# A change to a kernel

A Trainium2 kernel in Tile. Each change is traced through the code before it is run; then its result is given, and at the end why.

## The inputs

From the reference program:

~~~python
D_MODEL = 1024
BATCH = 1
SEQ = 256
DEPTH = 2
CTX_LEN = 256
GRID_W = 64
Q_BLOCK = 128
ROPE_THETA = 10000.0
NORM_EPS = 1e-6
HY_WIDTH = D_MODEL // 4
HY_SHORT = 3
HY_EMB = 33
HY_FILTER_HIDDEN = 64
HY_FAST_DECAY = 0.3
HY_SLOW_DECAY = 1.5
HY_DECAY_TARGET = 1e-2
DIFF_HEADS = 4
DIFF_WIDTH = D_MODEL // 4
DIFF_V_DIM = DIFF_WIDTH // DIFF_HEADS
DIFF_QK_DIM = DIFF_V_DIM // 2
GQA_HEAD_DIM = 64
GQA_WIDTH = D_MODEL // 2
GQA_HEADS = GQA_WIDTH // GQA_HEAD_DIM
GQA_KV_HEADS = GQA_HEADS // 4
GQA_REP = GQA_HEADS // GQA_KV_HEADS
MIX_WIDTH = HY_WIDTH + DIFF_WIDTH + GQA_WIDTH
OFF_DQ = 3 * HY_WIDTH
OFF_DK = OFF_DQ + 2 * DIFF_HEADS * DIFF_QK_DIM
OFF_DV = OFF_DK + 2 * DIFF_HEADS * DIFF_QK_DIM
OFF_GQ = OFF_DV + DIFF_WIDTH
OFF_GK = OFF_GQ + GQA_WIDTH
OFF_GV = OFF_GK + GQA_KV_HEADS * GQA_HEAD_DIM
IN_COLS = OFF_GV + GQA_KV_HEADS * GQA_HEAD_DIM
IN_SPLITS = [OFF_DQ, OFF_DK, OFF_DV, OFF_GQ, OFF_GK, OFF_GV]
D_FF = 256 * math.ceil(8 * D_MODEL / 3 / 256)
~~~

The reference program's inputs, by name, type and shape:

~~~text
x: float32 [1, 256, 1024]
c: float32 [1, 1024]
ctx: float32 [1, 256, 1024]
c_ctx: float32 [1024]
w_ada: float32 [2, 1024, 6144]
b_ada: float32 [2, 6144]
g_mix: float32 [2, 1024]
g_ffn: float32 [2, 1024]
w_in: float32 [2, 1024, 2304]
w_out: float32 [2, 1024, 1024]
hy_conv_w: float32 [2, 3, 768]
hy_conv_b: float32 [2, 768]
hy_w1: float32 [2, 33, 64]
hy_b1: float32 [2, 64]
hy_w2: float32 [2, 64, 64]
hy_b2: float32 [2, 64]
hy_w3: float32 [2, 64, 512]
hy_freq: float32 [2, 64]
hy_skip: float32 [2, 256]
diff_lq1: float32 [2, 32]
diff_lk1: float32 [2, 32]
diff_lq2: float32 [2, 32]
diff_lk2: float32 [2, 32]
diff_subln: float32 [2, 64]
gqa_qnorm: float32 [2, 64]
gqa_knorm: float32 [2, 64]
ffn_wg: float32 [1, 1024, 2816]
ffn_wu: float32 [1, 1024, 2816]
ffn_wd: float32 [1, 2816, 1024]
moe_router: float32 [1, 1024, 8]
moe_wg: float32 [1, 8, 1024, 3584]
moe_wu: float32 [1, 8, 1024, 3584]
moe_wd: float32 [1, 8, 3584, 1024]
g_final: float32 [1024]
~~~

## The kernel

This version passes the check below. Parts that the changes do not touch are left out, as marked.

~~~python
import math
from contextlib import ExitStack
import numpy as np
import concourse.bass as bass
import concourse.tile as tile
from concourse import mybir
from concourse._compat import with_exitstack
F32 = mybir.dt.float32
F32R = mybir.dt.float32r
I32 = mybir.dt.int32
AF = mybir.ActivationFunctionType
OP = mybir.AluOpType
AX = mybir.AxisListType
PSUM = bass.MemoryType.PSUM
D = 1024
KC = D // 128
SEQ = 256
DEPTH = 2
HY = 256
DFF = 2816
NE = 8
DFFE = 3584
EPS = 1e-6
DH, DQK, DV = 4, 32, 64
GH, GKV, GD = 8, 2, 64
OFF_DQ, OFF_DK, OFF_DV, OFF_GQ, OFF_GK = 768, 1024, 1280, 1536, 2048
R_CW, R_CB, R_SKIP, R_SUB, R_B1, R_B2, R_FREQ, R_GM, R_GF, R_BA = 0, 18, 24, 26, 27, 28, 29, 30, 38, 46
R_ALL = 94
MAGIC = 12582912.0
TWO_PI_HI = 6.28125
# ... lines 31 to 43 stand in the diff
    V, S, G, PE = nc.vector, nc.scalar, nc.gpsimd, nc.tensor
    def show(name, ap):
        if dbg is not None and name in dbg:
            nc.sync.dma_start(dbg[name], ap)
    def show4(name, aps):
        if dbg is not None and name in dbg:
            for t, ap in enumerate(aps):
                nc.sync.dma_start(dbg[name][:, t], ap)
    dr = ctx.enter_context(tc.tile_pool(name="spill", bufs=1, space=bass.MemoryType.DRAM))
    kq = ctx.enter_context(tc.tile_pool(name="keep", bufs=1))
    pa = ExitStack()
    kp = pa.enter_context(tc.tile_pool(name="consts", bufs=1))
    psum = pa.enter_context(tc.tile_pool(name="psum", bufs=2, space=PSUM))
    def bank(group, dt=F32):
        return psum.tile([128, 512], dt, name="ps" + group, tag=group, bufs=4 if group == "a" else 2)
    def run(g):
        for _ in g:
            pass
    def merge(*streams):
        done = [0] * len(streams)
        while True:
            left = [(done[j] / n, j) for j, (_, n) in enumerate(streams) if done[j] < n]
            if not left:
                break
            j = min(left)[1]
            next(streams[j][0], None)
            done[j] += 1
        for g, _ in streams:
# ... lines 72 to 75 left out
    def fr(ap):
        return ap.bitcast(F32)
# ... lines 78 to 84 left out
    identr = kq.tile([128, 128], F32R, name="identr")
    V.tensor_copy(identr, kc1[:, 0:128])
    nhalf = kq.tile([128, 16], F32, name="nhalf")
    V.memset(nhalf, -0.5)
    cst = kp.tile([128, KC, 32], F32, name="cst")
    V.memset(cst, 0.0)
    rT, gn, lam = [], [], []
    for i in range(DEPTH):
        rT.append(kp.tile([128, 128], F32, name=f"rT{i}"))
        ps = bank("t")
        PE.transpose(ps[:, 0:128], rows[:, i], ident)
# ... lines 96 to 100 left out
    def head_params():
        nc.sync.dma_start(vecs, I["p_vecs"].rearrange("(o l) c -> o l c", o=1).to_broadcast([128, 2, 256]))
        nc.sync.dma_start(rope, I["k_rope"].rearrange("(t p) c -> p t c", p=128))
        for i in range(DEPTH):
            V.tensor_scalar(vecs[:, i, 0:64], vecs[:, i, 0:64], -GD ** -0.5, None, op0=OP.mult)
            gn.append(vecs[:, i, 0:128].rearrange("p (a d) -> p a d", a=2))
            lam.append(kp.tile([128, 1], F32, name=f"lam{i}"))
# ... lines 108 to 116 left out
    def filters():
        with tc.tile_pool(name="flt", bufs=1) as fp:
# ... lines 119 to 132 left out
            for j in range(4):
# ... lines 134 to 136 left out
                S.activation(t[:, 0], raw, AF.Copy)
                G.tensor_sub(t[:, 1], raw, fr(t[:, 0]))
                dft.append(t)
                yield
            a = feat
            for w, r in ((w1.rearrange("k l n -> k (l n)"), R_B1), (w2, R_B2)):
                ps = bank("s")
                PE.matmul(ps[:, 0:256], w, a, start=True, stop=True)
                y = fp.tile([128, 256], F32, name="y", tag="hh")
                k = fp.tile([128, 256], F32, name="k", tag="hl")
# ... lines 147 to 149 left out
                G.tensor_scalar(k, k, MAGIC, None, op0=OP.subtract)
# ... lines 151 to 156 left out
            for i in range(DEPTH):
                o = slice(64 * i, 64 * i + 64)
                hd = []
                for t in range(2):
                    ps = bank("s")
                    PE.matmul(ps, a[o, 128 * t:128 * t + 128], w3[o], start=True, stop=True)
                    hd.append(fp.tile([128, 512], F32, name="hd", tag="hd", bufs=2))
                    V.tensor_mul(hd[t], ps, dec[:, t])
                    yield
                Hf[i] = dr.tile([128, 2, 2, 256], F32, name=f"hf{i}")
                for j in range(2):
# ... lines 168 to 173 left out
                    hh = fp.tile([128, 2, 256], F32R, name="hh", tag="hh")
                    hl = fp.tile([128, 2, 256], F32R, name="hl", tag="hl")
# ... lines 176 to 189 left out
    wp = pa.enter_context(tc.tile_pool(name="w", bufs=2))
    wk = pa.enter_context(tc.tile_pool(name="wk", bufs=2))
    up = pa.enter_context(tc.tile_pool(name="up", bufs=1))
    def wraw(src, a, b, pool=None, bufs=3):
        raw = (pool or wp).tile([128, a, b], F32, name="raw", tag="raw", bufs=bufs)
        nc.sync.dma_start(raw, src)
        return raw
    def wload(src, a, b, raw=None):
        raw = wraw(src, a, b) if raw is None else raw
        hi = wp.tile([128, a, b], F32R, name="whi", tag="whi")
        lo = wp.tile([128, a, b], F32R, name="wlo", tag="wlo")
# ... lines 201 to 203 left out
    def rows_k(w, c0, n, k0=0, k1=KC):
        return w[128 * k0:128 * k1, c0:c0 + n].rearrange("(k p) n -> p k n", p=128)
    def mm3(ps, l, r, first, last):
        PE.matmul(ps, l[0], r[0], start=first, stop=False)
        PE.matmul(ps, l[0], r[1], start=False, stop=False)
        PE.matmul(ps, l[1], r[0], start=False, stop=last)
    held, ada_tag = {}, ["t"]
# ... lines 211 to 225 left out
    def ada_cols(i, v, r=None, *pool, hbs=(0, 1)):
        yield from ada_part(i, v, *pool, hbs=hbs)
        adp = held.pop((i, v)) if 1 in hbs else held[i, v]
        ps = bank("t")
        k0, k1 = 4 * hbs[0], 4 * hbs[-1] + 4
# ... lines 231 to 252 left out
    def ada_sum(i, v, n, then, *args):
        acc = [wk.tile([128, D], F32, name="acc", tag="aTl" if s else "aTh") for s in range(n)]
        for k in range(KC):
            for hb in range(2):
                sl = slice(512 * hb, 512 * hb + 512)
                raw = wk.tile([128, 512], F32, name="raw", tag="t2k", bufs=4)
                c0 = D * v + 512 * hb
# ... lines 260 to 269 left out
    def sum_cols(i, v, acc, ones, r=None):
        n = len(acc)
        ps = bank("t")
# ... lines 273 to 293 left out
    def load_x(s):
        xs = [wk.tile([128, D], F32, name="xn", tag="aTl" if s else "aTh") for _ in range(2)]
# ... lines 296 to 298 left out
    def normed(H, s, xs=None):
        ss = wk.tile([128, 2, 2], F32, name="ss", tag="ss", bufs=2)
        rs = wk.tile([128, 2], F32, name="rs", tag="rs", bufs=2)
        if xs is None:
            srcs = H[2 * s:2 * s + 2]
            xs = [wk.tile([128, D], F32, name="xn", tag="aTl" if s else "aTh") for _ in range(2)]
        else:
            srcs = xs
        for hb in range(2):
            for t in range(2):
                sq = wk.tile([128, 512], F32, name="sq", tag="e", bufs=5)
# ... lines 310 to 317 left out
        ps = bank("ts"[k2 % 2])
# ... lines 319 to 333 left out
        for s, xs in enumerate(xss):
            for k2 in range(KC // 2):
                modulate(s, turn_x(xs, k2), k2, col_a, col_b, uh, ul)
    def xblock(u, w, c0, n, tiles, take, pst=None, done=0):
# ... lines 338 to 340 left out
        for k0 in range(done, KC, kc):
            hi, lo = wload(rows_k(w, c0, n, k0, k0 + kc), kc, n)
# ... lines 343 to 365 left out
    def evac(dst, src):
        evac_n[0] += 1
        if evac_n[0] % 2:
            S.activation(dst, src, AF.Copy)
        else:
            V.tensor_copy(dst, src)
# ... lines 372 to 383 left out
        ps = bank("t")
        for c in range(nk):
            PE.transpose(ps[:, 128 * c:128 * c + 128], a[:, 128 * c:128 * c + 128], ident)
        at = half_of("aTh")
# ... lines 388 to 403 left out
    def mixer(i, u, streams, pools, begun, first, extra):
# ... lines 405 to 408 left out
        def take_dqk(t, ps):
# ... lines 410 to 424 left out
            for g in range(0 if isq else 2, 4):
# ... lines 426 to 428 left out
                dst = (qT if g < 2 else kT)[:, 4 * (g % 2):4 * (g % 2) + 4, 128 * t:128 * t + 128]
# ... lines 430 to 497 left out
        def head_norm(src, nh, t, j):
            sq = wk.tile([128, nh, GD], F32, name="hsq", tag="t2k", bufs=4)
            ss = wk.tile([128, nh], F32, name="hss", tag=f"hss{j}", bufs=2)
# ... lines 501 to 512 left out
        def take_gq(g):
            def take(t, ps):
                r = head_norm(ps[:, 0:256].rearrange("p (h d) -> p h d", d=GD), 4, t, 0)
                st = wk.tile([128, 4, 2, GD], F32R, name="gst", tag="e", bufs=5)
                S.activation(st[:, :, 0], r, AF.Copy)
                V.tensor_sub(st[:, :, 1], r, fr(st[:, :, 0]))
                sf = st.rearrange("p h a d -> p h (a d)")
                ps = bank("t", F32R)
                for m in range(4):
                    PE.transpose(ps[:, 128 * m:128 * m + 128], sf[:, m], identr)
                evac(qg[0][:, 4 * g:4 * g + 4, 128 * t:128 * t + 128], fr(ps).rearrange("p (m q) -> p m q", q=128))
# ... lines 524 to 552 left out
        def hy_blocks():
            for grp in (2, 1, 0):
                pst = [bank("a") for _ in range(2)]
                for k0 in (0, 4):
                    hi, lo = wload(rows_k(w, 256 * grp, 256, k0, k0 + 4), 4, 256)
# ... lines 558 to 577 left out
        qg.append(ap_.tile([128, GH, ntok], F32R, name="qg", tag="X1"))
# ... lines 579 to 649 left out
                    t = [wk.tile([128, streams, 256], F32, name="pt", tag="t2k", bufs=4) for _ in range(2)]
# ... lines 651 to 674 left out
        def diff_norm():
            on = wk.tile([128, 4, 256], F32, name="on", tag="st", bufs=1)
            for t in range(nq):
                p3 = od[:, t].rearrange("p (h d) -> p h d", d=64)
                sq = wk.tile([128, DH, 64], F32, name="dsq", tag="t2k", bufs=4)
                ss = wk.tile([128, DH], F32, name="dss", tag="dss", bufs=2)
# ... lines 681 to 702 left out
    def project(y, w, nq, gate, H):
        for hb in range(2):
            pst = [bank("a") for _ in range(nq)]
            order = (4, 6, 2, 0)
            for k0 in order:
                hi, lo = wload(rows_k(w, 512 * hb, 512, k0, k0 + 2), 2, 512)
# ... lines 709 to 722 left out
    def dense_ffn(u, gate, H, ap_):
        FT = DFF // 128
        half = FT // 2
        for fh in range(2):
            hh = ap_.tile([128, half, 512], F32R, name="hh", tag="hh")
            hl = ap_.tile([128, half, 512], F32R, name="hl", tag="hl")
            for f0 in range(0, half, 2):
                nf = min(2, half - f0)
                c0 = 128 * (fh * half + f0)
                kc = 1024 // (128 * nf)
                pst = [(bank("a"), bank("a")) for _ in range(nf)]
                for k0 in range(0, KC, kc):
                    ws = [wload(rows_k(I[n][0], c0, 128 * nf, k0, k0 + kc), kc, 128 * nf)
                          for n in ("ffn_wg", "ffn_wu")]
                    for j in range(nf):
                        cs = slice(128 * j, 128 * j + 128)
                        for ps, w in zip(pst[j], ws):
                            for k in range(kc):
                                mm3(ps, (w[0][:, k, cs], w[1][:, k, cs]), (u[0][:, k0 + k], u[1][:, k0 + k]),
                                    k0 + k == 0, k0 + k == KC - 1)
                        yield
                for j in range(nf):
                    pg, pu = pst[j]
                    sg = wk.tile([128, 512], F32, name="sg", tag="t2k", bufs=4)
                    S.activation(sg, pg, AF.Silu)
                    V.tensor_mul(sg, sg, pu)
                    S.activation(hh[:, f0 + j], sg, AF.Copy)
                    V.tensor_sub(hl[:, f0 + j], sg, fr(hh[:, f0 + j]))
            for hb in range(2):
                pst = [bank(g) for g in "stst"]
                for f0 in range(0, half, 2):
                    nf = min(2, half - f0)
                    r0 = 128 * (fh * half + f0)
                    hi, lo = wload(I["ffn_wd"][0][r0:r0 + 128 * nf, 512 * hb:512 * hb + 512]
                                   .rearrange("(k p) n -> p k n", p=128), nf, 512)
                    for t in range(4):
                        tk = slice(128 * t, 128 * t + 128)
                        for j in range(nf):
                            mm3(pst[t], (hh[:, f0 + j, tk], hl[:, f0 + j, tk]), (hi[:, j], lo[:, j]),
                                f0 + j == 0, f0 + j == half - 1)
                    yield
                for t in range(4):
                    residual(pst[t], t, hb, gate[t // 2], H)
    def new_u():
        uh = up.tile([128, KC, 512], F32R, name="uh", tag="uh")
        ul = up.tile([128, KC, 512], F32R, name="ul", tag="ul")
        return uh, ul
    def gates(i, v, n, pool):
        gts = [pool.tile([128, D], F32, name="gt", tag=f"gt{s}") for s in range(n)]
# ... lines 772 to 774 left out
    def begin():
        pst = {t: bank("a") for t in range(4)}
        def products(ts, ws):
            for t in ts:
                tk = slice(128 * t, 128 * t + 128)
                for k in range(4):
                    hi, lo = [x[:, k % 2] for x in ws[k // 2]]
                    mm3(pst[t], (u[0][:, k, tk], u[1][:, k, tk]), (hi, lo), k == 0, False)
        ET = mybir.EngineType
        with tc.tile_pool(name="start", bufs=1) as stp, tc.manual_schedule(
                engines={ET.PE, ET.Activation, ET.DVE, ET.SP}):
# ... lines 786 to 795 left out
            raws = [wraw(rows_k(I["w_in"][0], OFF_DQ, 512, k0, k0 + 2), 2, 512) for k0 in (0, 2)]
# ... lines 797 to 812 left out
    H = hp = None
    for i in range(DEPTH):
        last = i == DEPTH - 1
        n = 1 if last else 2
        u = new_u()
        if H is None:
            begun = begin()
        else:
            norm_T(cols[i, 1], cols[i, 0], *u, [normed(H, s) for s in range(2)])
        show(f"u{i}", fr(u[0]))
        with ExitStack() as mx:
            def pools(name):
                return mx.enter_context(tc.tile_pool(name=f"{name}{i}", bufs=1))
            y = mixer(i, u, n, pools, begun if i == 0 else None, ((filters(), 18),) if i == 0 else (),
                      () if last else ((ada_cols(i, 3), AP + 1),
                                       (chain(ada_cols(i, 4, R_GF), ada_part(i, 2)), 2 * AP + 1)))
        if H is None:
            hp = ctx.enter_context(tc.tile_pool(name="res", bufs=1, side="right"))
            H = []
            for j, nm in enumerate(("x", "ctx")):
                h = hp.tile([128, 2, D], F32, name="H", tag=f"H{j}")
                S.dma_start(h, I[nm].rearrange("o (t p) d -> p (o t) d", p=128))
                H += [h[:, 0], h[:, 1]]
        with tc.tile_pool(name=f"prj{i}", bufs=1) as gp:
            gt = [held.pop((i, 2))] if last else gates(i, 2, n, gp)
            run(project(y, I["w_out"][i], 2 * n, gt, H))
        show4(f"h{i}", H)
        if not last:
            u = new_u()
            norm_T(cols[i, 4], cols[i, 3], *u, [normed(H, s) for s in range(2)])
            with tc.tile_pool(name="ffn", bufs=1) as fp:
                gt = [fp.tile([128, D], F32, name="gt", tag=f"gt{s}") for s in range(n)]
                for v in (2, 5):
                    held[i + 1, v] = wk.tile([128, D], F32, name="adp", tag="adp", bufs=2)
                ones = fp.tile([128, 128], F32, name="ones")
                G.memset(ones, 1.0)
                merge((dense_ffn(u, gt, H, fp), 2 * (21 + 12)),
                      (chain(ada_sum(i, 5, 2, sum_rows, ones, gt),
                             ada_sum(i + 1, 0, 2, sum_cols, ones), ada_sum(i + 1, 1, 2, sum_cols, ones, R_GM),
                             ada_sum(i + 1, 3, 1, sum_cols, ones), ada_sum(i + 1, 4, 1, sum_cols, ones, R_GF),
                             ada_sum(i + 1, 2, 1, sum_rows, ones, [held[i + 1, 2]]),
                             ada_sum(i + 1, 5, 1, sum_rows, ones, [held[i + 1, 5]])), 7 * (2 * KC + 1)))
            show4("hffn", H)
    i = DEPTH - 1
# ... lines 857 to 862 stand in the diff
    gtf = mr.tile([128, D], F32, name="gtf")
    with tc.tile_pool(name="route", bufs=1) as rp:
        krow = rp.tile([128, 392], F32, name="krow")
        S.dma_start(krow, I["k_row"].to_broadcast([128, 392]))
        jlt = krow[:, 0:64].rearrange("p (e j) -> p e j", j=8)
        rr = krow[:, 64:128].rearrange("p (r e) -> p r e", e=8)
        ee = krow[:, 128:192].rearrange("p (r e) -> p r e", e=8)
        capr = krow[:, 192:200]
        slot = krow[:, 200:392]
        ones = rp.tile([128, 128], F32, name="ones")
# ... lines 873 to 875 left out
        rw = rp.tile([128, KC, NE], F32, name="rw")
        S.dma_start(rw, I["moe_router"][0].rearrange("(k p) e -> p k e", p=128))
        rws = rp.tile([128, KC, 2, NE], F32R, name="rws")
        V.tensor_copy(rws[:, :, 0], rw)
        V.tensor_sub(rws[:, :, 1], rw, fr(rws[:, :, 0]))
        ps = bank("t")
        for k in range(KC):
            for a in range(2):
                PE.matmul(ps[0:16, 0:256], rws[:, k].rearrange("p a e -> p (a e)"), u[a][:, k, 0:256],
                          start=(k == 0 and a == 0), stop=(k == KC - 1 and a == 1))
        lt = rp.tile([16, 256], F32, name="lt")
        V.tensor_copy(lt, ps[0:16, 0:256])
        ps = bank("t")
        for t in range(2):
            PE.transpose(ps[:, 16 * t:16 * t + 16], lt[:, 128 * t:128 * t + 128], ident[0:16, 0:16])
        lp = rp.tile([128, 2, 2, NE], F32, name="lp")
        V.tensor_copy(lp.rearrange("p t a e -> p (t a e)"), ps[:, 0:32])
        lg = rp.tile([128, 2, NE], F32, name="lg")
        V.tensor_add(lg, lp[:, :, 0], lp[:, :, 1])
        S.activation(gtf, held.pop((i, 5)), AF.Copy)
        utok = [mr.tile([128, 2, D], F32R, name="utok", tag="hA", bufs=2), hp.tile([128, 2, D], F32R, name="utok", tag="H1")]
        for a in range(2):
            for t in range(2):
                for kh in range(2):
                    ps = bank("s", F32R)
                    for k in range(4):
                        PE.transpose(ps[:, 128 * k:128 * k + 128], u[a][:, 4 * kh + k, 128 * t:128 * t + 128], identr)
                    S.activation(utok[a][:, t, 512 * kh:512 * kh + 512], fr(ps), AF.Copy)
        def place(val, n, name):
            sh = [128, n, NE, NE]
            a = val[:, :, None, :].to_broadcast(sh)
            b = val[:, :, :, None].to_broadcast(sh)
            gt1 = rp.tile(sh, F32, name=name + "_gt")
            eq1 = rp.tile(sh, F32, name=name + "_eq")
            pl = rp.tile([128, n, NE], F32, name=name + "_pl")
            V.tensor_tensor(gt1, a, b, op=OP.is_gt)
            V.tensor_tensor(eq1, a, b, op=OP.is_equal)
            V.tensor_mul(eq1, eq1, jlt[:, None].to_broadcast(sh))
# ... lines 914 to 916 left out
        mask = rp.tile([128, 2, NE], F32, name="mask")
        V.tensor_scalar(mask, place(lg, 2, "l"), 2.0, None, op0=OP.is_lt)
        lm = rp.tile([128, 2], F32, name="lm")
        V.reduce_max(lm, lg, axis=AX.X)
        ge = rp.tile([128, 2, NE], F32, name="ge")
        V.tensor_sub(ge, lg, lm[:, :, None].to_broadcast([128, 2, NE]))
# ... lines 923 to 925 left out
        V.reduce_sum(gs, ge, axis=AX.X)
        V.reciprocal(gs, gs)
        gates_e = mr.tile([128, 2, NE], F32, name="gates_e")
        V.tensor_mul(gates_e, ge, gs[:, :, None].to_broadcast([128, 2, NE]))
        pc = bank("t")
        PE.matmul(pc[:, 0:8], ones, mask[:, 0], start=True, stop=False)
        PE.matmul(pc[:, 0:8], ones, mask[:, 1], start=False, stop=True)
        PE.matmul(pc[:, 8:16], tri, mask[:, 0], start=True, stop=True)
        PE.matmul(pc[:, 16:24], ones, mask[:, 0], start=True, stop=False)
        PE.matmul(pc[:, 16:24], tri, mask[:, 1], start=False, stop=True)
        cnt = rp.tile([128, 1, NE], F32, name="cnt")
        V.tensor_copy(cnt[:, 0], pc[:, 0:8])
        pos = rp.tile([128, 2, NE], F32, name="pos")
        V.scalar_tensor_tensor(pos, mask, -1000.0, pc[:, 8:24].rearrange("p (t e) -> p t e", e=8), op0=OP.mult,
                               op1=OP.add)
        perm = rp.tile([128, NE, NE], F32, name="perm")
        V.tensor_tensor(perm, place(cnt, 1, "c")[:, 0, None, :].to_broadcast([128, NE, NE]), rr, op=OP.is_equal)
        def permuted(val, n, dst):
            sh = [128, n, NE, NE]
            tmp = rp.tile(sh, F32, name="ptmp", bufs=2)
            V.tensor_mul(tmp, val[:, :, None, :].to_broadcast(sh), perm[:, None].to_broadcast(sh))
            V.reduce_sum(dst, tmp, axis=AX.X)
        cs = rp.tile([128, 1, NE], F32, name="cs")
        permuted(cnt, 1, cs)
        ov = rp.tile([128, NE], F32, name="ov")
        V.tensor_tensor(ov, cs[:, 0], capr, op=OP.is_gt)
        ctl = rp.tile([128, 9], F32, name="ctl")
        V.reduce_sum(ctl[:, 8:9], ov, axis=AX.X)
        et = rp.tile([128, NE, NE], F32, name="et")
        V.tensor_mul(et, perm, ee)
        V.reduce_sum(ctl[:, 0:8], et, axis=AX.X)
        ctli = mr.tile([128, 9], I32, name="ctli")
        V.tensor_copy(ctli, ctl)
        posr = rp.tile([128, 2, NE], F32, name="posr")
# ... lines 960 to 966 stand in the diff
                V.tensor_scalar(pick[:, t, c0:c0 + w], slot[:, b:b + w], posr[:, t, r:r + 1], None, op0=OP.is_equal)
    show("um", fr(utok[0]))
    show("gates", gates_e)
    pa.close()
    ids = {}
    def ex(r):
        if r not in ids:
            v = nc.values_load(ctli[0:1, r:r + 1], engines=[mybir.EngineType.SP], min_val=0, max_val=NE - 1)
            ids[r] = bass.ds(v, 1)
        return ids[r]
    pm = ctx.enter_context(ExitStack())
    rawp = pm.enter_context(tc.tile_pool(name="raws", bufs=RAW))
# ... lines 979 to 993 stand in the diff
    def mload(src, a, b):
        return split_w(load_raw(src, a, b), a, b)
    def wblock(w, e, r0, nr, c0, ncol):
        src = w[0][e, r0:r0 + nr, c0:c0 + ncol]
        return src.rearrange("o (k p) n -> p (o k) n", p=128)
# ... lines 999 to 1007 stand in the diff
    def drive(rounds):
        flat = [(n, s) for n, rnd in enumerate(rounds) for s in rnd]
        raws, tiles, ahead = {}, {}, [0, 0]
        def load(upto):
            while ahead[0] < min(upto, len(flat)):
                raws[ahead[0]] = load_raw(flat[ahead[0]][1][1](), *flat[ahead[0]][1][2])
                ahead[0] += 1
        def split(rnd):
            while ahead[1] < len(flat) and flat[ahead[1]][0] <= rnd:
                s = flat[ahead[1]][1]
                load(ahead[1] + 1)
                raw = raws.pop(ahead[1])
                tiles[ahead[1]] = (raw,) + (split_w(raw, *s[2]) if s[3] else ())
                ahead[1] += 1
        load(RAW)
        first_tokens()
        split(0)
        n = 0
        with tc.manual_schedule(engines={mybir.EngineType.PE}):
            for r, rnd in enumerate(rounds):
                split(r + 1)
                for i, s in enumerate(rnd):
                    if s[3]:
                        s[3](tiles[n + i])
                for i, s in enumerate(rnd):
                    if s[4]:
                        s[4](tiles[n + i])
                    tiles.pop(n + i)
                n += len(rnd)
                load(n + RAW)
                for fn, args in due.pop(now[0], []):
                    fn(*args)
                now[0] += 1
                if r == len(rounds) - 3:
                    fin.append(Final())
            while due:
# ... lines 1044 to 1102 stand in the diff
                        cs = slice(512 * h, 512 * h + 512)
# ... lines 1104 to 1129 stand in the diff
            if j == 0:
# ... lines 1131 to 1161 stand in the diff
                    src = hB[r, fb][:, c:c + 2]
                    S.activation(s[:, 0], src, AF.Copy)
# ... lines 1164 to 1222 stand in the diff
        g = gates_r[:, t, r:r + 1]
        if not fin:
            V.scalar_tensor_tensor(sl, o, g, sl, op0=OP.mult, op1=OP.add)
        else:
            with tc.issue_after(newest[0].ins):
# ... lines 1228 to 1244 stand in the diff
                V.tensor_add(o, o, part)
            S.activation(self.sq, o, AF.Square, accum_out=self.ss[:, t, hb:hb + 1])
            (V if hb else G).tensor_mul(o, o, self.gf[:, 512 * hb:512 * hb + 512])
            if hb == 1:
                o, ss = self.o[t], self.ss[:, t]
                V.tensor_add(ss[:, 2:3], ss[:, 0:1], ss[:, 1:2])
                V.tensor_scalar(ss[:, 2:3], ss[:, 2:3], 1.0 / D, EPS, op0=OP.mult, op1=OP.add)
                G.tensor_tensor(ss[:, 2:3], ss[:, 2:3], nhalf[:, 0:1], op=OP.pow)
                if t == 0:
                    V.tensor_scalar(o, o, ss[:, 2:3], None, op0=OP.mult)
                else:
# ... lines 1256 to 1271 stand in the diff
                nc.sync.dma_start(raw, ud[a][:, 4 * kh:4 * kh + 4])
# ... lines 1273 to 1283 stand in the diff
                        wt = mload(wblock(w, es, 512 * kh, 512, 256 * fb, 256), 4, 256)
                        for j in range(2):
                            cs_ = slice(128 * j, 128 * j + 128)
                            for k in range(4):
                                kk = 4 * kh + k
                                mm3(ps[j], (wt[0][:, k, cs_], wt[1][:, k, cs_]), (uT[0][:, kk], uT[1][:, kk]),
                                    kk == 0, kk == KC - 1)
                    for j in range(2):
                        sj = sg[:, 256 * j:256 * j + 256]
                        if a == 0:
                            S.activation(sj, ps[j], AF.Silu)
                        else:
                            V.tensor_mul(sj, sj, ps[j])
                            S.activation(hh[:, j], sj, AF.Copy)
                            V.tensor_sub(hl[:, j], sj, fr(hh[:, j]))
                for j in range(2):
                    wd = mload(wblock(WD, es, 256 * fb + 128 * j, 128, 0, D), 1, D)
                    for t in range(2):
                        tk = slice(128 * t, 128 * t + 128)
                        for hb in range(2):
                            hs = slice(512 * hb, 512 * hb + 512)
                            mm3(d[t][hb], (hh[:, j, tk], hl[:, j, tk]), (wd[0][:, 0, hs], wd[1][:, 0, hs]),
                                fb == 0 and j == 0, fb == DFFE // 256 - 1 and j == 1)
            for t in range(2):
                for hb in range(2):
                    sl = acc[0][:, t, 512 * hb:512 * hb + 512]
# ... lines 1310 to 1314 left out
def constants():
# ... lines 1316 to 1326 left out
    for hd in (DQK, GD):
        m = hd // 4
# ... lines 1329 to 1346 left out
    e, j = np.meshgrid(np.arange(NE), np.arange(NE), indexing="ij")
    k["k_row"] = np.concatenate([(j < e).ravel(), e.ravel(), j.ravel(), CAPS,
# ... lines 1349 to 1351 left out
def packed(a):
    rows = np.zeros((DEPTH, 128, 128), np.float32)
    for r, n in ((R_CW, "hy_conv_w"), (R_CB, "hy_conv_b"), (R_SKIP, "hy_skip"), (R_GM, "g_mix"), (R_GF, "g_ffn"),
                 (R_BA, "b_ada")):
        v = np.asarray(a[n]).reshape(DEPTH, -1, 128)
        rows[:, r:r + v.shape[1]] = v
# ... lines 1358 to 1367 left out
def kernel(**inputs):
# ... lines 1369 to 1371 left out
    arrays, I = {}, {}
# ... lines 1373 to 1375 left out
    for n, a in data.items():
        arrays[f"in_{n}_dram"] = a
        I[n] = nc.dram_tensor(f"in_{n}_dram", a.shape, mybir.dt.from_np(a.dtype), kind="ExternalInput").ap()
    out = nc.dram_tensor("out_0_dram", (1, SEQ, D), F32, kind="ExternalOutput").ap()
# ... lines 1380 to 1383 left out
~~~

## The check

Each version is built for the chip and then run in the instruction-level simulator with its race detector on. The run must end, and the outputs must be finite and agree with the reference within bounds. A version can fail by a data race, a semaphore race, a deadlock, NaN or inf, wrong values, a read of memory that it has not written, or a refusal by the build. The simulator fills memory that was never written with NaN and refuses most reads of bytes that still belong to an earlier tile. Tile gives a tile its slot at its first write; tiles of one tag take their slots in the order in which the code first writes them, while other ready work may be reordered; a deadlock over slots is found when the kernel is built. The race detector takes semaphore waits and drains, with what follows from them, as order. Queue order serves between TensorE's matmuls and transposes, except in the row-tile case below; on another engine it does not order a compute instruction's write after an earlier compute instruction's read, whatever the distance. It also counts as data races, when nothing orders them, two engines on one PSUM bank and 32-partition quadrant, reads included; two matmuls from different row tiles of one tiling mode into one bank and quadrant; and two Pool instructions in which different Q7 cores both read or both write the same 16 partitions, the cores being counted from each operand's start partition. A wait on an engine's compute instruction covers its earlier compute instructions. Most reads of SBUF or PSUM bytes last written under another tensor's name are refused, padding included.

## Change 1, to the kernel above

~~~diff
--- before.py
+++ after.py
@@ -31,13 +31,13 @@
 TWO_PI_MID = float(np.float32(2 * math.pi - 6.28125))
 TWO_PI_LO = float(np.float32(2 * math.pi - 6.28125 - np.float64(np.float32(2 * math.pi - 6.28125))))
 PI_SAFE = 3.1415925
-CAPS = [192, 160, 128, 128, 64, 64, 64, 32]
-COLS = [(0, 0, 0, "B"), (128, 1, 0, "B"), (256, 2, 0, "B"), (384, 3, 0, "B"), (512, 0, 128, "A"), (576, 4, 0, "A"),
-        (640, 5, 0, "A"), (704, 6, 0, "A"), (768, 1, 128, "C"), (800, 7, 0, "C")]
+CAPS = [192, 160, 96, 96, 64, 64, 64, 32]
+COLS = [(0, 0, 0, "B"), (128, 1, 0, "B"), (256, 0, 128, "A"), (320, 4, 0, "A"), (384, 5, 0, "A"), (448, 6, 0, "A"),
+        (512, 1, 128, "C"), (544, 2, 0, "C"), (576, 2, 32, "C"), (608, 2, 64, "C"), (640, 3, 0, "C"), (672, 3, 32, "C"),
+        (704, 3, 64, "C"), (736, 7, 0, "C")]
 WIDE = {"B": 128, "A": 64, "C": 32}
-RAW = 11
+RAW = 14
 UPS = [(0, 1024), (1024, 1024), (2048, 1024), (3072, 512)]
-COST = {"B": 1.39, "A": 0.87, "C": 0.44}
 @with_exitstack
 def trunk(ctx: ExitStack, tc: tile.TileContext, I, out, dbg=None):
     nc = tc.nc
@@ -857,6 +857,9 @@
     u = new_u()
     norm_T(cols[i, 4], cols[i, 3], *u, [normed(H, 0)])
     ud = [dr.tile([128, KC, 256], F32, name=f"ud{a}") for a in range(2)]
+    hd = dr.tile([128, 2, D], F32, name="hd")
+    for t in range(2):
+        S.dma_start(hd[:, t], H[t])
     for a in range(2):
         S.dma_start(ud[a], fr(u[a][:, :, 0:256]))
     mr = ctx.enter_context(tc.tile_pool(name="moer", bufs=1, side="right"))
@@ -960,7 +963,7 @@
         permuted(pos, 2, posr)
         gates_r = mr.tile([128, 2, NE], F32, name="gates_r")
         permuted(gates_e, 2, gates_r)
-        pick = mr.tile([128, 2, 832], F32R, name="pick")
+        pick = mr.tile([128, 2, 768], F32R, name="pick")
         for c0, r, b, kind in COLS:
             w = WIDE[kind]
             for t in range(2):
@@ -979,15 +982,15 @@
     mp = pm.enter_context(tc.tile_pool(name="moe", bufs=1))
     mps = pm.enter_context(tc.tile_pool(name="mps", bufs=4, space=PSUM))
     def mbank(tag, dt=F32):
-        return mps.tile([128, 512], dt, name="m" + tag, tag=tag, bufs={"b": 5, "a": 2, "q": 1}[tag])
+        return mps.tile([128, 512], dt, name="m" + tag, tag=tag, bufs={"b": 3, "a": 3, "q": 2}[tag])
     def load_raw(src, a, b):
         raw = rawp.tile([128, a, b], F32, name="raw", tag="raw")
         nc.sync.dma_start(raw, src)
         return raw
     newest = [None]
     def split_w(raw, a, b):
-        hi = mp.tile([128, a, b], F32R, name="whi", tag="whi", bufs=4)
-        lo = mp.tile([128, a, b], F32R, name="wlo", tag="wlo", bufs=4)
+        hi = mp.tile([128, a, b], F32R, name="whi", tag="whi", bufs=3)
+        lo = mp.tile([128, a, b], F32R, name="wlo", tag="wlo", bufs=3)
         S.activation(hi, raw, AF.Copy)
         newest[0] = V.tensor_sub(lo, raw, fr(hi))
         return hi, lo
@@ -999,9 +1002,14 @@
     WG, WU, WD = I["moe_wg"], I["moe_wu"], I["moe_wd"]
     NF = DFFE // 128
     xs, acc = {}, []
-    colof = {(kind, r): c0 for c0, r, _, kind in COLS}
-    parts = {r: [k for k in "BAC" if (k, r) in colof] for r in range(NE)}
-    hB, hA, half = {}, {}, {}
+    units = {r: [] for r in range(NE)}
+    for c0, r, _, kind in COLS:
+        u = units[r]
+        if kind == "C" and u and u[-1][0] == "C" and len(u[-1]) == 2:
+            u[-1] += (c0,)
+        else:
+            u.append((kind, c0))
+    hB, hF, half = {}, {}, {}
     now, due = [0], {}
     def after(n, fn, *args):
         due.setdefault(now[0] + n, []).append((fn, args))
@@ -1044,59 +1052,59 @@
                 now[0] = min(due)
                 for fn, args in due.pop(now[0]):
                     fn(*args)
-    def beside(main, others):
-        mean = (sum(s[0] for s in main) + sum(s[0] for s in others)) / (len(main) + len(others))
-        out, owed, j = [], 0.0, 0
-        for n in range(0, len(main), 2):
-            rnd = main[n:n + 2]
-            owed += sum(s[0] - mean for s in rnd)
-            left = len(main) - 60 - n
-            while j < len(others) and (owed >= 0 or len(others) - j > 2 * left):
-                owed -= mean - others[j][0]
-                rnd.append(others[j])
-                j += 1
-            out.append(rnd)
+    def beside(main, others, tail):
+        out, j, n = [], 0, len(main) // 2
+        for i in range(n):
+            upto = (i + 1) * (len(others) - tail) // n
+            out.append(main[2 * i:2 * i + 2] + others[j:upto])
+            j = upto
+        while j < len(others):
+            out.append(others[j:j + 4])
+            j += 4
         return out
-    def gather(tiles):
-        c0 = colof[tiles[0]]
-        whole = tiles[0][0] != "B"
-        n = sum(WIDE[t[0]] for t in tiles)
-        for t in tiles:
-            w = WIDE[t[0]]
-            xs[t] = mp.tile([128, KC, w], F32, name="xA", tag="x" + t[0], bufs={"A": 4, "C": 2}[t[0]]) if whole else mp.tile(
-                [128, KC, 2, w], F32R, name="xB", tag="xB", bufs=4)
+    def weave(*streams):
+        out, done = [], [0] * len(streams)
+        total = [sum(map(len, g)) for g in streams]
+        while any(streams):
+            j = min((done[j] / total[j], j) for j in range(len(streams)) if streams[j])[1]
+            g = streams[j].pop(0)
+            done[j] += len(g)
+            out += g
+        return out
+    def gather(c0, n, dst):
         for k in range(KC):
             ps = mbank("b")
             for a in range(2):
-                o = ps[:, 0:n] if whole else ps[:, n * a:n * a + n]
+                o = ps[:, n * a:n * a + n] if len(dst) > 1 else ps[:, 0:n]
                 for t in range(2):
                     PE.matmul(o, utok[a][:, t, 128 * k:128 * k + 128], pick[:, t, c0:c0 + n],
-                              start=(t == 0 and not (whole and a)), stop=(t == 1 and not (whole and not a)))
-            for t in tiles:
-                w, j = WIDE[t[0]], colof[t] - c0
-                if whole:
-                    evac(xs[t][:, k], ps[:, j:j + w])
-                else:
-                    evac(xs[t][:, k], ps.rearrange("p (a s) -> p a s", a=2)[:, :, j:j + w])
-    def mm_few(o, n, x, w, first, last):
-        s = x.shape[1]
-        for h in range(128 // s):
-            PE.matmul(o[s * h:s * h + s, 0:n], x, w[:, n * h:n * h + n], start=first, stop=last,
-                      tile_position=(0, s * h), skip_group_check=True)
+                              start=(t == 0 and (len(dst) > 1 or a == 0)), stop=(t == 1 and (len(dst) > 1 or a == 1)))
+            if len(dst) > 1:
+                for j, x in enumerate(dst):
+                    evac(x[:, k], ps.rearrange("p (a s) -> p a s", a=2)[:, :, 128 * j:128 * j + 128])
+            else:
+                evac(dst[0][:, k], ps[:, 0:n])
+    def mm_few(o, n, xs_, w, first, last):
+        for j, x in enumerate(xs_):
+            s = x.shape[1]
+            for h in range(128 // s):
+                PE.matmul(o[s * h:s * h + s, n * j:n * j + n], x, w[:, n * h:n * h + n], start=first, stop=last,
+                          tile_position=(0, s * h), skip_group_check=True)
     def products(r, dense, few, load, shape):
-        fns = [fn if any(k in parts[r] for k in ks) else None for fn, ks in ((dense, "B"), (few, "AC"))]
-        return sum(COST[k] for k in parts[r]), load, shape, *fns
+        fns = [fn if any((u[0] == "B") == (fn is dense) for u in units[r]) else None for fn in (dense, few)]
+        return r, load, shape, *fns
     def up(r, fb):
         bk = {}
         c0, width = UPS[fb]
         kn = 1024 // width
-        ring = "b" if "B" in parts[r] else "a"
+        ring = "b" if units[r][0][0] == "B" else "a"
         def step(j, k0):
             first, last = k0 == 0, k0 + kn == KC
             def dense(wt):
+                u = units[r][0]
                 if first:
-                    bk["B"] = [mbank(ring) for _ in range(width // 512)]
-                x, o = xs["B", r], bk["B"]
+                    bk[u] = [mbank(ring) for _ in range(width // 512)]
+                x, o = xs[u], bk[u]
                 for i in range(kn):
                     k = k0 + i
                     for h, oh in enumerate(o):
@@ -1104,26 +1112,26 @@
                         mm3(oh, (x[:, k, 0], x[:, k, 1]), (wt[1][:, i, cs], wt[2][:, i, cs]), first and i == 0,
                             last and i == kn - 1)
                 if last:
-                    after(0, activate, "B", r, fb, j, o)
+                    activate(u, r, fb, j, o)
             def few(wt):
-                kind = parts[r][-1]
-                if first:
-                    bk[kind] = [mbank(ring)]
-                x, o = xs[kind, r], bk[kind]
-                for i in range(kn):
-                    mm_few(o[0], width * WIDE[kind] // 128, x[:, k0 + i], wt[0][:, i], first and i == 0,
-                           last and i == kn - 1)
-                if last:
-                    after(0, activate, kind, r, fb, j, o)
+                for u in units[r]:
+                    if u[0] != "B":
+                        if first:
+                            bk[u] = [mbank(ring)]
+                        for i in range(kn):
+                            mm_few(bk[u][0], width * WIDE[u[0]] // 128, [x[:, k0 + i] for x in xs[u]], wt[0][:, i],
+                                   first and i == 0, last and i == kn - 1)
+                        if last:
+                            activate(u, r, fb, j, bk[u])
             return products(r, dense, few, lambda: wblock((WG, WU)[j], ex(r), 128 * k0, 128 * kn, c0, width),
                             (kn, width))
-        return [step(j, k0) for j in range(2) for k0 in range(0, KC, kn)]
-    def activate(kind, r, fb, j, o):
-        w = UPS[fb][1] * WIDE[kind] // 128
+        return [[step(j, k0) for j in range(2) for k0 in range(0, KC, kn)]]
+    def activate(u, r, fb, j, o):
+        w = UPS[fb][1] * WIDE[u[0]] // 128 * (len(u) - 1)
         if j == 0:
-            half[kind, r] = mp.tile([128, 1024], F32, name="sgB", tag="big", bufs=3) if kind == "B" else mp.tile(
-                [128, 512], F32, name="sgA", tag="sgA", bufs=2)
-        sg = half[kind, r]
+            n = 8 * WIDE[u[0]] * (len(u) - 1)
+            half[u] = mp.tile([128, n], F32, name="sg", tag={1024: "big", 512: "sgA", 256: "sgC"}[n], bufs=3)
+        sg = half[u]
         for h, oh in enumerate(o):
             n = min(512, w - 512 * h)
             s = sg[:, 512 * h:512 * h + n]
@@ -1131,31 +1139,35 @@
                 S.activation(s, oh[:, 0:n], AF.Silu)
             else:
                 V.tensor_mul(s, s, oh[:, 0:n])
-                after(1 + h, turn, kind, r, fb, h, s)
-    def turn(kind, r, fb, h, s):
+                after(1 + h, turn, u, r, fb, h, s)
+    def turn(u, r, fb, h, s):
         q = mbank("q")
         n = s.shape[1] // 128
         for c in range(n):
             PE.transpose(q[:, 128 * c:128 * c + 128], s[:, 128 * c:128 * c + 128], ident)
-        f0, g = UPS[fb][0] // 128, 128 // WIDE[kind]
-        q4 = q[:, 0:128 * n].rearrange("p (c s) -> p c s", s=128)
-        if kind == "B":
-            if h == 0:
-                hB[r, fb] = mp.tile([128, 8, 128], F32, name="hB", tag="hB", bufs=4)
-            evac(hB[r, fb][:, 4 * h:4 * h + n], q4)
-        else:
-            if fb == 0:
-                hA[r] = mr.tile([128, NF, WIDE[kind]], F32, name="hA", tag="hA", bufs=2)
-            evac(hA[r][:, f0:f0 + g * n].rearrange("p (a c) s -> p c a s", a=g),
-                 q4.rearrange("p c (a s) -> p c a s", a=g))
+        w, m = WIDE[u[0]], len(u) - 1
+        f0, g, n = UPS[fb][0] // 128, 128 // w, n // m
+        for j in range(m):
+            q4 = q[:, 128 * n * j:128 * n * j + 128 * n].rearrange("p (c s) -> p c s", s=128)
+            if u[0] == "B":
+                if h == 0:
+                    hB[r, fb] = mp.tile([128, 8, 128], F32, name="hB", tag="hB", bufs=4)
+                evac(hB[r, fb][:, 4 * h:4 * h + n], q4)
+            else:
+                if fb == 0 and j == 0:
+                    hF[u] = mr.tile([128, NF, m, w], F32, name="hF", tag="hA" if m * w == 64 else "hC",
+                                    bufs=2 if m * w == 64 else 3)
+                evac(hF[u][:, f0:f0 + g * n, j].rearrange("p (a c) s -> p c a s", a=g),
+                     q4.rearrange("p c (a s) -> p c a s", a=g))
     def down(r):
         o, cut = {}, {}
-        ring = "b" if "B" in parts[r] else "a"
+        ring = "b" if units[r][0][0] == "B" else "a"
         def step(f):
             first, last = f == 0, f == NF - 1
             def dense(wt):
+                u = units[r][0]
                 if first:
-                    o["B"] = [mbank(ring) for _ in range(2)]
+                    o[u] = [mbank(ring) for _ in range(2)]
                 fb, c = divmod(f, 8)
                 if f % 2 == 0:
                     s = mp.tile([128, 2, 2, 128], F32R, name="stB", tag="stB", bufs=2)
@@ -1164,59 +1176,68 @@
                     V.tensor_sub(s[:, 1], src, fr(s[:, 0]))
                     cut[0] = s
                 s = cut[0]
-                for h, oh in enumerate(o["B"]):
+                for h, oh in enumerate(o[u]):
                     cs = slice(512 * h, 512 * h + 512)
                     mm3(oh, (s[:, 0, f % 2], s[:, 1, f % 2]), (wt[1][:, 0, cs], wt[2][:, 0, cs]), first, last)
-                if last and parts[r] == ["B"]:
-                    after(0, finish, r, o)
+                if last:
+                    take(u, o[u])
             def few(wt):
-                kind = parts[r][-1]
-                if first:
-                    o[kind] = [mbank(ring)]
-                mm_few(o[kind][0], 8 * WIDE[kind], hA[r][:, f], wt[0][:, 0], first, last)
+                for u in units[r]:
+                    if u[0] != "B":
+                        if first:
+                            o[u] = [mbank(ring)]
+                        mm_few(o[u][0], 8 * WIDE[u[0]], [hF[u][:, f, j] for j in range(len(u) - 1)], wt[0][:, 0],
+                               first, last)
+                        if last:
+                            take(u, o[u])
                 if last:
-                    after(0, finish, r, o)
+                    after(0, finish, r)
             return products(r, dense, few, lambda: wblock(WD, ex(r), 128 * f, 128, 0, D), (1, D))
-        return [step(f) for f in range(NF)]
-    def finish(r, o):
-        ys, pt = {}, {}
-        for kind in parts[r]:
-            ys[kind] = []
-            for ob in o[kind]:
-                n = min(512, 8 * WIDE[kind])
-                y = mp.tile([128, 2, 512], F32R, name="y" + kind, tag="big", bufs=3)[:, :, 0:n]
-                S.activation(y[:, 0], ob[:, 0:n], AF.Copy)
-                V.tensor_sub(y[:, 1], ob[:, 0:n], fr(y[:, 0]))
-                ys[kind].append(y)
-            c0, w = colof[kind, r], WIDE[kind]
-            if kind == "B":
-                pds = [pick[:, t, c0:c0 + 128] for t in range(2)]
-            else:
-                g = 128 // w
-                pd = mp.tile([128, 2, g, w], F32R, name="pd", tag="pt")
-                G.tensor_copy(pd, fr(pick[:, :, None, c0:c0 + w]).to_broadcast([128, 2, g, w]))
-                pds = [pd[:, t].rearrange("p a s -> p (a s)") for t in range(2)]
-            q = mbank("q", F32R)
-            for t in range(2):
-                PE.transpose(q[:, 128 * t:128 * t + 128], pds[t], identr)
-            p = mp.tile([128, 2, 128], F32R, name="pt" + kind, tag="pt" + kind)
-            evac(p, fr(q[:, 0:256]).rearrange("p (t s) -> p t s", s=128))
-            pt[kind] = p
-        n = 256 if "C" in parts[r] else 512
+        return [[step(f) for f in range(NF)]]
+    ys = {}
+    def take(u, o):
+        ys[u] = []
+        n = min(512, 8 * WIDE[u[0]] * (len(u) - 1))
+        for ob in o:
+            y = mp.tile([128, 2, 512], F32R, name="y" + u[0], tag="big", bufs=3)[:, :, 0:n]
+            S.activation(y[:, 0], ob[:, 0:n], AF.Copy)
+            V.tensor_sub(y[:, 1], ob[:, 0:n], fr(y[:, 0]))
+            ys[u].append(y)
+    def finish(r):
+        pt = {}
+        for u in units[r]:
+            w = WIDE[u[0]]
+            for j, c0 in enumerate(u[1:]):
+                if u[0] == "B":
+                    pds = [pick[:, t, c0:c0 + 128] for t in range(2)]
+                else:
+                    g = 128 // w
+                    pd = mp.tile([128, 2, g, w], F32R, name="pd", tag="pt", bufs=2)
+                    G.tensor_copy(pd, fr(pick[:, :, None, c0:c0 + w]).to_broadcast([128, 2, g, w]))
+                    pds = [pd[:, t].rearrange("p a s -> p (a s)") for t in range(2)]
+                q = mbank("q", F32R)
+                for t in range(2):
+                    PE.transpose(q[:, 128 * t:128 * t + 128], pds[t], identr)
+                p = mp.tile([128, 2, 128], F32R, name="pt" + u[0], tag="ptF", bufs=4)
+                evac(p, fr(q[:, 0:256]).rearrange("p (t s) -> p t s", s=128))
+                pt[u, j] = p
+        n = 256 if any(u[0] == "C" for u in units[r]) else 512
         for j, (c0, t) in enumerate((c0, t) for c0 in range(0, D, n) for t in range(2)):
-            after(1 + j, scatter, r, t, c0, n, ys, pt)
+            after(1 + j, scatter, r, t, c0, n, pt)
     fin = []
-    def scatter(r, t, c0, n, ys, pt):
+    def scatter(r, t, c0, n, pt):
         o = mbank("q")[:, 0:n]
         ops = []
-        for kind in parts[r]:
-            w = WIDE[kind]
-            for a in range(2):
-                if kind == "B":
-                    ops.append((pt[kind][:, t], ys[kind][c0 // 512][:, a, c0 % 512:c0 % 512 + n]))
-                else:
-                    q, i = divmod(c0, 8 * w)
-                    ops.append((pt[kind][w * q:w * q + w, t], ys[kind][0][w * q:w * q + w, a, i:i + n]))
+        for u in units[r]:
+            w = WIDE[u[0]]
+            for j in range(len(u) - 1):
+                for a in range(2):
+                    if u[0] == "B":
+                        ops.append((pt[u, j][:, t], ys[u][c0 // 512][:, a, c0 % 512:c0 % 512 + n]))
+                    else:
+                        q, i = divmod(c0, 8 * w)
+                        i += 8 * w * j
+                        ops.append((pt[u, j][w * q:w * q + w, t], ys[u][0][w * q:w * q + w, a, i:i + n]))
         for j, (l, m) in enumerate(ops):
             PE.matmul(o, l, m, start=(j == 0), stop=(j == len(ops) - 1))
         sl = acc[0][:, t, c0:c0 + n]
@@ -1228,17 +1249,21 @@
                 V.scalar_tensor_tensor(sl, o, g, gtf[:, c0:c0 + n], op0=OP.mult, op1=OP.mult)
                 fin[0].add(t, c0 // 512, sl)
     def whole(r):
-        return [s for fb in range(len(UPS)) for s in up(r, fb)] + down(r)
+        return [g for fb in range(len(UPS)) for g in up(r, fb)] + down(r)
+    def flat(groups):
+        return [s for g in groups for s in g]
     class Final:
         def __init__(self):
-            self.gf = mp.tile([128, D], F32, name="gf", tag="xB", bufs=4)
+            self.gf = mp.tile([128, D], F32, name="gf", tag="xB")
             nc.sync.dma_start(self.gf, I["g_final"].rearrange("(o d) -> o d", o=1).to_broadcast([128, D]))
-            self.o = [mp.tile([128, D], F32, name="fo", tag="xB", bufs=4) for _ in range(2)]
-            self.sq = mp.tile([128, 512], F32, name="fsq", tag="sgA", bufs=2)
-            self.ss = mp.tile([128, 2, 3], F32, name="fss", tag="pt")
+            fo = hp.tile([128, 2, D], F32, name="fo", tag="H0")
+            nc.sync.dma_start(fo, hd)
+            self.o = [fo[:, t] for t in range(2)]
+            self.sq = mp.tile([128, 512], F32, name="fsq", tag="sgA", bufs=3)
+            self.ss = mp.tile([128, 2, 3], F32, name="fss", tag="pt", bufs=2)
             for t in range(2):
-                G.tensor_mul(self.o[t], acc[0][:, t], gtf)
-                G.tensor_add(self.o[t], self.o[t], H[t])
+                G.tensor_mul(acc[0][:, t], acc[0][:, t], gtf)
+                G.tensor_add(self.o[t], self.o[t], acc[0][:, t])
         def add(self, t, hb, part=None):
             o = self.o[t][:, 512 * hb:512 * hb + 512]
             if part is not None:
@@ -1256,16 +1281,23 @@
                     S.activation(o, o, AF.Copy, scale=ss[:, 2:3])
                 nc.sync.dma_start(out[0, 128 * t:128 * t + 128], o)
     def first_tokens():
-        gather([("B", 0), ("B", 1)])
-        gather([k for k in colof if k[0] != "B"])
-        gather([("B", 2), ("B", 3)])
+        xB = [mp.tile([128, KC, 2, 128], F32R, name="xB", tag="xB"),
+              hp.tile([128, KC, 2, 128], F32R, name="xB", tag="H0")]
+        gather(0, 256, xB)
+        xF = mp.tile([128, KC, 512], F32, name="xF", tag="xF")
+        gather(256, 512, [xF])
+        for r in range(NE):
+            for u in units[r]:
+                w = WIDE[u[0]]
+                xs[u] = xB[u[1] // 128] if u[0] == "B" else [xF[:, :, c0 - 256:c0 - 256 + w] for c0 in u[1:]]
         acc.append(hp.tile([128, 2, D], F32, name="acc", tag="H1"))
         G.memset(acc[0], 0.0)
-    drive(beside([s for r in range(4) for s in whole(r)], [s for r in range(4, 8) for s in whole(r)]))
+    drive(beside(flat(whole(1) + whole(0)), weave(whole(7), whole(2) + whole(3)) + flat(whole(4) + whole(5) + whole(6)),
+                 8))
     flag = nc.values_load(ctli[0:1, 8:9], min_val=0, max_val=NE)
     with tc.If(flag > 0):
         G.memset(acc[0], 0.0)
-        uT = [mp.tile([128, KC, 256], F32R, name=f"uT{a}", tag="xB", bufs=4) for a in range(2)]
+        uT = [mp.tile([128, KC, 256], F32R, name=f"uT{a}", tag=("xB", "xF")[a]) for a in range(2)]
         for a in range(2):
             for kh in range(2):
                 raw = rawp.tile([128, 4, 256], F32, name="raw", tag="raw")
@@ -1273,11 +1305,11 @@
                 S.activation(uT[a][:, 4 * kh:4 * kh + 4], raw, AF.Copy)
         for e in range(NE):
             es = slice(e, e + 1)
-            d = [[mbank("b") for _ in range(2)] for _ in range(2)]
+            d = [[mbank("b"), mbank("ba"[t])] for t in range(2)]
             for fb in range(DFFE // 256):
                 hh = mp.tile([128, 2, 256], F32R, name="hh", tag="big", bufs=3)
                 hl = mp.tile([128, 2, 256], F32R, name="hl", tag="big", bufs=3)
-                sg = mp.tile([128, 512], F32, name="sgf", tag="sgA", bufs=2)
+                sg = mp.tile([128, 512], F32, name="sgf", tag="sgA", bufs=3)
                 for a, w in enumerate((WG, WU)):
                     ps = [mbank("a")[:, 0:256] for _ in range(2)]
                     for kh in range(2):
~~~

### Trace

1. Hunks in order.
- Constants: `CAPS` becomes 192,160,96,96,64,64,64,32; `COLS` has 14 entries over 768 columns; `RAW` goes 11 to 14; `COST` goes.
- `hd`: a DRAM spill of H[0], H[1], written from the Activation queue.
- `pick`: 832 to 768 columns.
- Pools: `mbank` rings b 3, a 3, q 2 (8 banks as before); `whi`/`wlo` 4 to 3.
- `units` replaces `colof`/`parts`; `hF` replaces `hA`.
- `beside`, `weave`, `gather`, `mm_few`, `products`: new order of steps and new column packing.
- `up`, `activate`, `turn`: `activate` is now called directly; `sg` takes tag "big", "sgA" or "sgC", three slots each.
- `down`, `take`, `finish`, `scatter`: `y` (tag "big", 3) is made in `take`; `pd` tag "pt" 2; `p` tag "ptF" 4.
- `Final`: `gf` in the single "xB" slot, `fo` in "H0", `acc` scaled in place.
- `first_tokens`, `drive` call, fallback: new tiles under xB, xF, H0; fallback banks b, b, b, a.

2. Columns. Does COLS cover each capacity? Rank 0: 128+64=192. Rank 1: 128+32=160. Ranks 2 and 3: 3×32=96. Ranks 4 to 6: 64. Rank 7: 32. The last column ends at 736+32=768, the new `pick` width. The largest slice of `slot` is 128:192, inside its 192. This closes on `pick = mr.tile([128, 2, 768]`.

3. Units. Pairing by `len(u[-1]) == 2` gives rank 0 (B,0),(A,256); rank 1 (B,128),(C,512); rank 2 (C,544,576),(C,608); rank 3 (C,640,672),(C,704); ranks 4, 5, 6 one A each; rank 7 (C,736). `u = units[r]` rebinds the outer name `u`, but every printed later use goes through `utok`, `ud` or a local.

4. `hd` and H0. Who writes `hd` before `nc.sync.dma_start(fo, hd)`? The two trips of the loop `S.dma_start(hd[:, t], H[t])`, together covering [128,2,D]. The H0 slot then goes H, `xB[1]`, `fo`: 8 KiB each (8·2·128·4 = 2·1024·4). `xB[1]` is read only by rank 1's products, long before Final. No unwritten read here.

5. `gather`. For n=256 and two destinations, `ps[:, 256a:256a+256]` fills 512 columns, and the evacuation picks 128j..128j+128 of each half. For n=512 the group starts at t=0, a=0 and stops at t=1, a=1. Consistent.

6. Step counts. `up` gives 16, 16, 16 and 8 steps (kn=1 for width 1024, kn=2 for 512), and `down` 28: `whole` is 84. main = whole(1)+whole(0) = 168 steps, n=84. others = 6·84 = 504; with tail 8, `upto = (i+1)*496//84`; two rounds of 4 follow, so 86 rounds.

7. When does each rank finish? Rank 1's last step is main[83], in round 41 (main[82:84]). `few` ends with `after(0, finish, r)`, so finish(1) runs at now=41 and its scatters (n=256 because it has C, eight of them) at 42 to 49.

8. The weave of whole(7) against whole(2)+whole(3), by done/total: 16/0, 16/32, 32/32, 32/84, 48/84, 48/100, 56/100, 56/116, 84/116, then 132, 140, 168. The last item, index 251, is rank 3's down step f=27. Round 41 ends at 42·496//84 = 248 and round 42 at 43·496//84 = 253, so index 251 falls in round 42. Rank 3's `take` and `finish` run in round 42 and its eight scatters at 43 to 50.

9. Does tag "big" survive that overlap? It has `bufs=3`. Rank 1's `take` in round 41 writes two y for B (two banks) and one for C: three slots, all held. Rank 1's scatters run over c0 = 0,0,256,256,512,512,768,768. y[0] of B (`ys[u][c0 // 512]`) is last read by the fourth, at 45; y[1] by the last, at 49. The C y is last read at 49 too, since with w=32 every c0 takes another 32 partitions of the same tile. No slot comes free before scatter 45.

10. Rank 3's `take` in round 42 wants two "big" slots, one per unit. Its first scatter, due at 43, lists operands from both units: `for u in units[r]` appends `ys[u][0][...]` for each. So that matmul reads both new y tiles. They cannot be written before rank 1's scatters of rounds 45 and 49 have been read through.

11. Can TensorE run rank 1's scatters of 44 to 49 ahead of rank 3's of 43? The loop stands under `tc.manual_schedule(engines={mybir.EngineType.PE})`, which by its name keeps PE in code order, and the Trainium skill's TensorE page says matmuls start and complete in program order. In `due[43]` rank 3's first scatter precedes every item of `due[45]`. So PE waits for y of rank 3, that waits for a "big" slot, and the slot waits for a later PE matmul. This is a closed cycle.

12. Is there a second witness? "ptF" has four slots. Rank 1 holds two (one per column block) until its last scatter at 49. Rank 3's `finish` in round 42 makes three: (C,640), (C,672), (C,704). The third waits for round 49, while rank 3's scatter at 43 reads all three. The same cycle arises, independently of "big". Later, rank 0's `sg` in "big" (first activate in round 45) queues behind both y of rank 3, but the cycle is already closed.

13. Remaining: Final. `if r == len(rounds) - 3` is round 83, the last main round. Rank 0's f=27 is main[167], round 83; finish(0) runs at 83 and its scatters at 84 to 87, all with `fin` set. Rank 6 ends in round 85 and scatters at 86 to 89, also with `fin` set. Each (t, hb) then gets two `fin[0].add` calls, and the first already squares and multiplies by `gf` and, at `hb == 1`, normalises the row and sends `out`; the second adds rank 6's part to normalised values. That is finite but wrong, and met only if the kernel were built.

14. Space: "big" 12 KiB is unchanged, four xB slots (32 KiB) become 8 KiB plus xF 16 KiB, and the xA tiles go; RAW adds three raw tiles of 4 KiB. The total cannot be formed from the printed lines. Fallback banks b×3 plus a×1 leave two a banks for `ps`, which fits.

15. Weighing. Two slot cycles (big and ptF) hold on every schedule that keeps PE in code order, and they are met when the kernel is built. The double `add` after Final would give wrong values, but later. The forecast is a deadlock over slots, found at the build.

Verdict before the run: it deadlocks (chance of passing: 4 in 100).

### Result

The version deadlocked.

~~~text
DeadlockException: Deadlock detected!
Tile yC_13519 (needed by I-13520, InstActivation from kernel.py::1203) is waiting for a slot of tag 'big' of pool 'moe' (bufs=3); all of that tag's slots are held by yB_13327, yB_13330, yC_13341.
Tile ptC_13569 (needed by I-13570, InstTensorCopy from kernel.py::371) is waiting for a slot of tag 'ptF' of pool 'moe' (bufs=4); all of that tag's slots are held by ptB_13437, ptC_13444, ptC_13555, ptC_13562.
Tile pd_16221 (needed by I-16222, InstTensorCopy from kernel.py::1216) is waiting for a slot of tag 'pt' of pool 'moe' (bufs=2); all of that tag's slots are held by pd_14515, pd_15489.
Tile whi_13641 (needed by I-13643, InstActivation from kernel.py::994) is waiting for a slot of tag 'whi' (without tag= or offset=, a tile's tag is its name) of pool 'moe' (bufs=3); all of that tag's slots are held by whi_13571, whi_13575, whi_13637.
Tile raw_13645 (needed by I-13646, InstDMACopy from kernel.py::988) is waiting for a slot of tag 'raw' (without tag= or offset=, a tile's tag is its name) of pool 'raws' (bufs=14); all of that tag's slots are held by raw_13532, raw_13534, raw_13536, raw_13538, raw_13540, raw_13542, raw_13579, raw_13581, raw_13611, raw_13613, raw_13615, raw_13617, raw_13619, raw_13621.
Tile gf_16228 (needed by I-16229, InstDMACopy from kernel.py::1258) is waiting for a slot of tag 'xB' of pool 'moe' (bufs=1); all of that tag's slots are held by xB_8367.
If the tiles on a line above must be live at the same time, raise bufs= for their tag or give some of them another tag.
  line 1412, in kernel: with tile.TileContext(nc) as tc:
~~~

## Trying a fix

Steps 9 to 12: yC_13519 and ptC_13569 are rank 3's, behind rank 1's yB_13327, yB_13330, yC_13341 and ptB_13437, ptC_13444. Reordering ranks spares space. A tail of 24 mends step 13; one `start` per bank stops `mm_few`'s second block clearing the first's written-bits.

~~~diff
--- before.py
+++ after.py
@@ -1089,5 +1089,5 @@
             s = x.shape[1]
             for h in range(128 // s):
-                PE.matmul(o[s * h:s * h + s, n * j:n * j + n], x, w[:, n * h:n * h + n], start=first, stop=last,
+                PE.matmul(o[s * h:s * h + s, n * j:n * j + n], x, w[:, n * h:n * h + n], start=first and j == 0, stop=last,
                           tile_position=(0, s * h), skip_group_check=True)
     def products(r, dense, few, load, shape):
@@ -1293,6 +1293,6 @@
         acc.append(hp.tile([128, 2, D], F32, name="acc", tag="H1"))
         G.memset(acc[0], 0.0)
-    drive(beside(flat(whole(1) + whole(0)), weave(whole(7), whole(2) + whole(3)) + flat(whole(4) + whole(5) + whole(6)),
-                 8))
+    drive(beside(flat(whole(1) + whole(0)), flat(whole(2) + whole(3)) + weave(whole(7), whole(4)) + flat(whole(5) + whole(6)),
+                 24))
     flag = nc.values_load(ctli[0:1, 8:9], min_val=0, max_val=NE)
     with tc.If(flag > 0):
~~~

Ranks 2, 3, 7 and 4 now finish in rounds 14, 29, 53 and 58, clear of rank 1's 41 to 49; "big" peaks at 3, "ptF" at 3, "hA" at 2. `Final` follows round 87, rank 0's last scatter, and rank 6 starts scattering at 90. No tile grows. The risks are the space total, which the printed lines do not settle, and faults in left-out lines. Chance of passing: 72 in 100.

The patched version passed the check.

The run confirms that the cycle is gone, that the build orders the whole kernel, and that the outputs agree; the patched version was not run on a chip. No run tested the `start` or tail edit alone, so neither is proven needed. The reordering cures the fault without a new wait or tile. It gives up the early weave of rank 7. The tail of 24, not the reordering, lengthens the drive from 86 to 90 rounds. The try's peak of 3 for "big" counts held slots only: in round 45 rank 0's `sg` is a fourth request while rank 1's three y tiles are alive. It waits safely, because TensorE needs nothing from that `sg` before rank 1's scatter of round 45, which is the last reader of the first y. "big" keeps three slots, so another order of ranks can close the cycle again.

## Why change 1 failed

The deciding rule comes from the message and the code: a tag deadlocks when its slots are all held by tiles whose last readers stand, in an engine's fixed order, behind an instruction that needs a further tile of that tag. Before the change the y tiles already shared "big", but each kind's p tile had its own tag, `"pt" + kind`, and no rank had three C strips.

Two further rules bear on faults that the deadlock hid, neither shown by a run. By the Trainium skill's page "PSUM — Partial Sum Buffer", a matmul that starts a group clears the written-bits of the whole bank in the quadrants it writes, and the next matmul of an open group there overwrites. Two column blocks advanced together in one bank may therefore have one start between them in each quadrant, on the first. And `Final` must follow the scatters of all ranks but the last, since `add` squares and scales a half at each call and, at the call for `hb == 1`, normalises and stores the whole row.

On a chip. The build stops while the instructions are being ordered, so no program exists and nothing reaches a chip.

The trace in hindsight. The forecast was right, with the real cause. Steps 9 to 12 decided it, and they hold.

Step 11 took TensorE's fixed order from the name `manual_schedule`; the reported cycle fits it.

Step 13's second fault holds on recount but was not run: ranks 0 and 6 both scatter after `Final`. The patched version lacks it: tail 24 gives 90 rounds, so `Final` follows round 87, where rank 0's last scatter stands, and rank 6 scatters from 90.

Missed: no step tested `mm_few`. Its j=1 `start=first` clears the bank's written-bits in j=0's quadrants, so j=0's first product is overwritten; this too was not run. The patched version has `first and j == 0`.

To carry over. When a change reorders interleaved work and lets several ranks share one tag, list for each tag the tiles alive in the round where two ranks finish close together. Compare that with `bufs` and with the engine whose order is fixed: a request beyond `bufs` may wait, as long as that engine reaches the reads that free a slot before it needs the waiting tile.
